# A change to a kernel

A Trainium2 kernel in raw Bass. Each change is traced through the code before it is run; then its result is given, and at the end why.

## The inputs

From the reference program:

~~~python
D_MODEL = 2048
BATCH = 1
SEQ = 256
DEPTH = 1
HEAD_DIM = 128
N_HEADS_DIL = 8
N_HEADS_FOX = 8
D_DIL = N_HEADS_DIL * HEAD_DIM
D_FOX = N_HEADS_FOX * HEAD_DIM
DIL_PATTERNS = ((128, 1), (512, 4), (2048, 16))
MAX_WINDOW = 2048
Q_BLOCK = 128
ROPE_THETA = 500000.0
ROPE_DIM = HEAD_DIM // 4
D_FF = 5632
NORM_EPS = 1e-6
IN_SPLITS = (D_DIL, D_DIL, D_DIL, D_FOX, D_FOX, D_FOX, N_HEADS_FOX, D_MODEL, D_MODEL)
IN_COLS = sum(IN_SPLITS)
kernel_name = "hybrid_dilated_fox_gated_macaron"
_drawn_inputs = setup_inputs
def setup_inputs(seed: int = 0) -> dict:
    key = jax.random.key(seed)
    ks = jax.random.split(key, 20)
    f32 = jnp.float32
    def w(k, shape, fan_in):
        return jax.random.normal(k, shape, f32) * fan_in ** -0.5
    def gain(k):
        return 1.0 + 0.02 * jax.random.normal(k, (DEPTH, D_MODEL), f32)
    return {
        "x": jax.random.normal(ks[0], (BATCH, SEQ, D_MODEL), f32),
        "ffn1_norm": gain(ks[1]),
        "ffn1_w_gate": w(ks[2], (DEPTH, D_MODEL, D_FF), D_MODEL),
        "ffn1_w_up": w(ks[3], (DEPTH, D_MODEL, D_FF), D_MODEL),
        "ffn1_w_down": w(ks[4], (DEPTH, D_FF, D_MODEL), D_FF),
        "mix_norm": gain(ks[5]),
        "w_in": w(ks[6], (DEPTH, D_MODEL, IN_COLS), D_MODEL),
        "b_forget": 4.0 + jax.random.normal(ks[7], (DEPTH, N_HEADS_FOX), f32),
        "b_gate_dil": 0.02 * jax.random.normal(ks[8], (DEPTH, D_MODEL), f32),
        "b_gate_fox": 0.02 * jax.random.normal(ks[9], (DEPTH, D_MODEL), f32),
        "w_proj_dil": w(ks[10], (DEPTH, D_DIL, D_MODEL), D_DIL),
        "w_proj_fox": w(ks[11], (DEPTH, D_FOX, D_MODEL), D_FOX),
        "w_out": w(ks[12], (DEPTH, D_MODEL, D_MODEL), D_MODEL),
        "ffn2_norm": gain(ks[13]),
        "ffn2_w_gate": w(ks[14], (DEPTH, D_MODEL, D_FF), D_MODEL),
        "ffn2_w_up": w(ks[15], (DEPTH, D_MODEL, D_FF), D_MODEL),
        "ffn2_w_down": w(ks[16], (DEPTH, D_FF, D_MODEL), D_FF),
        "final_norm": 1.0 + 0.02 * jax.random.normal(ks[17], (D_MODEL,), f32),
    }
def setup_inputs(seed=0):
    import zlib
    import numpy as np
    out = dict(_drawn_inputs(seed))
    spreads = {}
    factors = {'ffn1_norm': 6.193,
     'mix_norm': 8.0,
     'b_gate_dil': 49.476,
     'b_gate_fox': 47.422,
     'ffn2_norm': 7.144,
     'final_norm': 7.996}
    for name, (base, spread) in spreads.items():
        noise = np.random.default_rng([zlib.crc32(name.encode()), seed]).standard_normal(out[name].shape)
        drawn = base * np.exp(spread * noise) if base else spread * noise
        out[name] = __import__('jax').numpy.asarray(drawn.astype(out[name].dtype))
    for name, factor in factors.items():
        out[name] = (out[name] * factor).astype(out[name].dtype)
    return out
~~~

## The kernel

This version passes the check below. Parts that the changes do not touch are left out, as marked.

~~~python
import numpy as np
import concourse.bass as bass
from concourse import mybir
F32 = mybir.dt.float32
F32R = mybir.dt.float32r
BF16 = mybir.dt.bfloat16
ALU = mybir.AluOpType
ACT = mybir.ActivationFunctionType
AXIS_X = mybir.AxisListType.X
P = 128
SEQ = 256
TT = SEQ // P
D_MODEL = 2048
D_FF = 5632
HEADS = 8
D_MIX = HEADS * P
ROPE_DIM = P // 4
# ... lines 18 to 23 left out
CH = 512
KT = D_MODEL // P
CT = CH // P
NN = D_MODEL // CH
# ... lines 28 to 30 left out
LOADS = 4
FFN_RING, MIX_RING = 6, 4
WIDE, HALF_W, DOWN = 8, 4, 8
FIRST, STEP = 2 * WIDE, 33
FIRST_LOADS, STEP_LOADS = FIRST // 2, 12
STEPS = FF_CHUNKS - 1
FFN_SLABS = FIRST + STEPS * STEP + DOWN
# ... lines 38 to 44 stand in the diff
M_DIRECT_AT, M_DIRECT_GROUP, M_DIRECT_LOADS = (7, 16), 3, (2, 5)
M_PROJ_AT, M_PROJ_LOADS, M_DOWN_AT, MERGE_STEP, MERGE_LOADS = 25, 8, 33, 41, 16
M_FREE = (-6, -4, -2, 0, 5, 7, 9, 14, 16, 18, 23, 25, 27, 29, 31, 33)
M_PAIRS, M_SUMS, M_COMBINED = 3, 12, 5
M_THIRD, M_SPLIT_COUNT = 2, (1, 3, 2)
M_TOKENS_AT = M_PROJ_AT + 3
MERGES = NN - 1
# ... lines 52 to 58 stand in the diff
PAIR_AT, PAIR_GROUPS, PAIR_SLABS = (0, 7, 18), (1, 2, 3), 7
PAIRS = len(PAIR_AT)
DIRECT_AT, DIRECT_GROUP = 14, 0
DOWN_AT = STEP - DOWN
T3, T1, T2, T4 = 0, 1, 2, 3
S1, S2, S3, S4 = 0, 1, 2, 3
PRODUCTS = (("sum", T3), ("gate", 0), ("sum", T1), ("sum", T2), ("up", 1), ("sum", T4), ("gate", 1))
SUM_PLACE = {T3: 0, T2: 0, T1: 1, T4: 1}
SUMS_STEP = 4 * PAIRS
SUMS = SUMS_STEP * STEPS
PAIR_LOADS, DIRECT_LOADS, DOWN_LOADS = ((0, 1), (2, 3), (6, 7)), (4, 5), 8
FREE = (-6, -4, -2, 0, 5, 7, 12, 14, 16, 18, 23, 25)
def step_slab(r):
    for pair, first in enumerate(PAIR_AT):
# ... lines 73 to 78 left out
    for pair, first in enumerate(M_PAIR_AT):
        if first <= r < first + PAIR_SLABS:
            return "paired", pair, r - first
    for d, first in enumerate(M_DIRECT_AT):
# ... lines 83 to 86 left out
F_ROWS = P
C_ID, C_CUM, C_DIL, C_COS, C_SIN, C_TRI, C_END = 0, 128, 384, 768, 832, 896, 1024
def constants():
# ... lines 90 to 99 left out
    for t in range(TT):
        ang = (t * P + p).astype(np.float32)[:, None] * inv_freq[None, :].astype(np.float32)
        at = t * ROPE_DIM
        c[:, C_COS + at:C_COS + at + ROPE_DIM] = np.tile(np.cos(ang), 2)
# ... lines 104 to 106 left out
class Place:
    def __init__(self, start, load, per=0, loads=0, i=None):
        assert load % LOADS == 0 and loads % LOADS == 0
        self.start, self.load, self.per, self.loads, self.i = start, load, per, loads, i
        if start < MIX:
            self.origin, self.ring = 0, FFN_RING
        elif start < FFN2:
            self.origin, self.ring = MIX, MIX_RING
        else:
            self.origin, self.ring = FFN2_ORIGIN, FFN_RING
    def slab(self, offset):
        n = self.start + offset
        return n if self.i is None else self.i * self.per + n
    def slot(self, offset):
        assert self.per % self.ring == 0
        return (self.start + offset - self.origin) % self.ring
    def landed(self, l):
# ... lines 124 to 132 stand in the diff
def first_place(f):
    return Place(FFN_START[f], FFN_LOAD[f])
def step_place(f, s, stride=0, i=None):
    return Place(FFN_START[f] + FIRST + s * STEP, FFN_LOAD[f] + FIRST_LOADS + s * STEP_LOADS,
                 stride * STEP, stride * STEP_LOADS, i)
def last_place(f):
    return Place(FFN_START[f] + LAST, FFN_LOAD[f] + FIRST_LOADS + STEPS * STEP_LOADS)
def build(nc, x, ffn1_norm, ffn1_w_gate, ffn1_w_up, ffn1_w_down, mix_norm, w_in, b_forget,
# ... lines 141 to 148 left out
    in_w, out_w = rows(w_in), rows(w_out)
# ... lines 150 to 152 left out
    def sb(name, shape, dt=F32):
# ... lines 154 to 161 left out
    raw = sb("raw", [P, LOADS, CT, CH])
# ... lines 163 to 166 left out
    hT_lo = sb("hT_lo", [P, CT, SEQ], F32R)
    merge_pairs = nc.alloc_sbuf_tensor_at("merge_pairs", [P, 2, 4, 2, P], F32, offset=hT_at)
    qT_at = nc.sbuf_base
    qT = sb("qT", [P, 2 * HEADS, SEQ])
    kT_at = nc.sbuf_base
    kT = sb("kT", [P, 2 * HEADS, SEQ])
    assert kT_at - qT_at == nc.sbuf_base - kT_at == 2 * HEADS * SEQ * 4
# ... lines 174 to 184 stand in the diff
    merge_lo = nc.alloc_sbuf_tensor_at("merge_lo", [P, 2, 4, 2, P], F32R, offset=v_at + 16 * P * 4)
    merge_at = nc.sbuf_base
    chunk_buf = sb("chunk_buf", [P, TT, CH])
    merge_sum_0 = nc.alloc_sbuf_tensor_at("merge_sum_0", [P, 2, CH], F32, offset=merge_at)
    merge_third = nc.alloc_sbuf_tensor_at("merge_third", [P, 4, 2, P], F32, offset=merge_at)
# ... lines 190 to 193 left out
    gate_buf = sb("gate_buf", [P, 2, TT, CH])
# ... lines 195 to 200 left out
    pair_sums = nc.alloc_sbuf_tensor_at("pair_sums", [P, 4, 2, P], F32, offset=bias_at)
    probs_at = nc.sbuf_base
    partial = sb("partial", [P, 3, CH])
# ... lines 204 to 207 left out
    tab = sb("tab", [P, C_END])
# ... lines 209 to 212 left out
    rope_a = sb("rope_a", [P, TT, CT, ROPE_DIM])
    rope_b_at = nc.sbuf_base
    rope_b = sb("rope_b", [P, TT, CT, ROPE_DIM])
# ... lines 216 to 243 left out
    rstd = sb("rstd", [P, TT])
    rstd_q = sb("rstd_q", [P, TT])
# ... lines 246 to 249 left out
    ps = nc.alloc_psum_tensor("ps", [P, 8, CH], F32)
    A, B, C, T = 0, 2, 4, 6
    SCORES, PROBS_T, QK_T, HEAD_OUT = 4, 5, 6, 7
    M1, M6, M7, M5, GATE, UP1, UP0 = 0, 1, 2, 3, 4, 6, 7
# ... lines 254 to 259 stand in the diff
    def slot_lo(place, offset):
        s = place.slot(offset)
        return w_lo[:, s] if s < MIX_RING else more_lo[:, s - MIX_RING]
    def raw_half(place, offset):
        return raw[:, offset // 2 % LOADS, offset % 2 * 2:offset % 2 * 2 + 2, :]
    def step_source(r):
        kind, pair, o = step_slab(r)
        if kind == "paired":
            what, which = PRODUCTS[o]
            if what == "sum":
                return sums[:, SUM_PLACE[which]], None
            l = PAIR_LOADS[pair][what == "gate"]
# ... lines 272 to 277 stand in the diff
    def merge_source(r):
        kind, which, o = merge_slab(r)
        if kind == "paired":
            what, part = PRODUCTS[o]
            if what == "sum":
                return merge_sums[SUM_PLACE[part]], None
            l = M_PAIR_LOADS[which][what == "gate"]
# ... lines 285 to 287 left out
    ident = tab[:, C_ID:C_ID + P]
    cum = tab[:, C_CUM:C_CUM + 2 * P]
    dil_bias = tab[:, C_DIL:C_DIL + 3 * P]
    def sem(name):
        return nc.alloc_semaphore(name)
    raw_landed = [sem(f"raw_landed{n}") for n in range(LOADS)]
# ... lines 294 to 297 left out
    first_gains_landed = sem("first_gains_landed")
    gains_landed = sem("gains_landed")
    forget_landed = sem("forget_landed")
# ... lines 301 to 306 stand in the diff
    merge_s_lo = sem("merge_s_lo")
    merge_summed = sem("merge_summed")
    merge_m1_copied = sem("merge_m1_copied")
# ... lines 310 to 318 left out
    hi_ready = sem("hi_ready")
    lo_ready = sem("lo_ready")
    slab_done = sem("slab_done")
# ... lines 322 to 331 left out
    rstd_ready = sem("rstd_ready")
# ... lines 333 to 339 left out
    evac = sem("evac")
    rotated = sem("rotated")
    turned = sem("turned")
    qk_raw = sem("qk_raw")
    qk_out = sem("qk_out")
# ... lines 345 to 347 left out
    ft_copied = sem("ft_copied")
# ... lines 349 to 382 left out
    out_ready = [[sem(f"out_ready{t}_{n}") for n in range(NN)] for t in range(TT)]
# ... lines 384 to 386 left out
    COMBINED = 5
    GAINED = {(t, n): TT * n + t + 1 if n < 2 else TT * (1 + t) + n + 1 for n in range(NN) for t in range(TT)}
    HID = {0: 0, "mix": FF_CHUNKS * TT, 1: (FF_CHUNKS + NN) * TT}
# ... lines 390 to 395 stand in the diff
    block = nc.Block()
    with block:
        @block.sync
        def _(sp):
            sp.dma_start(gain_rows[:, :], ffn1_norm.rearrange("l (k p) -> (l k) p", p=P))\
# ... lines 401 to 404 left out
            def load(place, offset, src):
                l = offset // 2
                if place.load + l >= LOADS:
                    sp.wait_ge(lo_ready, place.slab(offset - 2 * LOADS + 2))
                sp.dma_start(raw[:, l % LOADS], src).then_inc(raw_landed[l % LOADS], 16)
            def load_wide(place, offset, w, cols, k_tiles=KT):
                for kk in range(k_tiles // CT):
                    load(place, offset + 2 * kk, w[:, CT * kk:CT * (kk + 1), cols])
# ... lines 413 to 415 left out
            def load_step(place, l, src):
                sp.wait_ge(lo_ready, place.slab(FREE[l]))
                sp.dma_start(raw[:, l % LOADS], src).then_inc(raw_landed[l % LOADS], 16)
            def ffn(f):
                first = first_place(f)
                if f == 0:
                    load_x(0)
                    sp.dma_start(raw[:, 0, 0:2], gate_w[0][:, 0:2, 0:CH]).then_inc(first_half_landed, 16)
                    load_x(1)
                    sp.dma_start(raw[:, 0, 2:4], gate_w[0][:, 2:4, 0:CH]).then_inc(raw_landed[0], 16)
# ... lines 426 to 433 left out
                with sp.Fori(0, STEPS) as i:
# ... lines 435 to 443 left out
                    load_group(PAIR_LOADS[2][0], PAIR_GROUPS[2], up_w)
                    load_group(PAIR_LOADS[2][1], PAIR_GROUPS[2], gate_w)
                    for n in range(NN):
# ... lines 447 to 456 stand in the diff
                    load_wide(place, part * WIDE, in_w, bass.ds(i * CH + (3 + part) * D_MIX, CH))
            def merge(place, n, cols, proj_cols, gd_cols, gf_cols):
                if n is not None:
                    sp.wait_ge(gate_pre, n * (2 * TT))
                for g, b in enumerate((b_gate_dil, b_gate_fox)):
                    sp.dma_start(gate_bias[:, g, :], b[:, cols].broadcast_to([P, CH]))\
# ... lines 463 to 469 left out
            for q in range(MERGES):
                place, n = merge_place(q), q + 1
                gates = (G_COL + D_MODEL + n * CH, G_COL + n * CH)
                sp.wait_ge(gate_pre, n * (2 * TT))
# ... lines 474 to 476 left out
                def load_merge(l, src):
                    sp.wait_ge(lo_ready, place.slab(M_FREE[l]))
                    sp.dma_start(raw[:, l % LOADS], src).then_inc(raw_landed[l % LOADS], 16)
# ... lines 480 to 508 left out
        def scaled(n, t):
            return hidden[:, t] if n % 2 == 0 else partial[:, t]
# ... lines 511 to 514 left out
        def tiles(ap):
            return ap.rearrange("p (k c) -> p k c", c=P)
        @block.tensor
        def _(pe):
            def pe_loop(n):
                return nc.Fori(0, n, engines=(mybir.EngineType.PE,), hint_back_edge=True)
            def slab(place, offset, banks, lhs, k0, first, last):
                hi_w, lo_w = slot_hi(place, offset), slot_lo(place, offset)
                pe.wait_ge(lo_ready, place.slab(offset + 1))
                for j in range(2):
                    for t in range(TT):
                        hi, lo = lhs(k0 + j, t)
                        acc = ps[:, banks[t], :]
                        nc.tensor.matmul(acc, hi, hi_w[:, j], start=first and j == 0, stop=False)
                        nc.tensor.matmul(acc, hi, lo_w[:, j], start=False, stop=False)
                        done = nc.tensor.matmul(acc, lo, hi_w[:, j], start=False,
                                                stop=last and j == 1)
                done.then_inc(slab_done, 1)
            def product(place, offset, bank, lhs, first, last):
                hi_w, lo_w = slot_hi(place, offset), slot_lo(place, offset)
                pe.wait_ge(lo_ready, place.slab(offset + 1))
                acc = ps[:, bank, :]
                for j in range(2):
                    hi, lo = lhs(j)
                    nc.tensor.matmul(acc, hi, hi_w[:, j], start=first and j == 0, stop=False)
                    nc.tensor.matmul(acc, hi, lo_w[:, j], start=False, stop=False)
                    done = nc.tensor.matmul(acc, lo, hi_w[:, j], start=False, stop=last and j == 1)
                done.then_inc(slab_done, 1)
            def of_x(k, t):
                return xT_hi[:, k, tokens(t)], xT_lo[:, k, tokens(t)]
# ... lines 545 to 548 left out
            def wide(place, offset, banks, o):
                slab(place, offset + o, (banks, banks + 1), of_x, 2 * o, o == 0, o == WIDE - 1)
# ... lines 551 to 627 left out
                def of_tile(odd, t):
                    return lambda j: of_x(CT * PAIR_GROUPS[pair] + 2 * j + odd, t)
# ... lines 630 to 634 left out
            def ffn(f, b):
# ... lines 636 to 676 left out
                first = first_place(f)
# ... lines 678 to 689 left out
            def direct_up(place, offset, k0, first, last):
                hi_w, lo_w = slot_hi(place, offset), slot_lo(place, offset)
                pe.wait_ge(lo_ready, place.slab(offset + 1))
                for j in range(2):
                    for t, bank in ((0, UP0), (1, UP1)):
                        hi, lo = of_x(k0 + j, t)
                        acc = ps[:, bank, :]
                        begin = first and j == 0 and t == 1
                        end = last and j == 1 and t == 1
                        nc.tensor.matmul(acc, hi, hi_w[:, j], start=begin, stop=False)
                        nc.tensor.matmul(acc, hi, lo_w[:, j], start=False, stop=False)
                        done = nc.tensor.matmul(acc, lo, hi_w[:, j], start=False, stop=end)
                done.then_inc(slab_done, 1)
            def transpose_qk(t, count, from_sem, from_count):
                pe.wait_ge(from_sem, from_count)
                if t > 0:
                    pe.wait_ge(qk_out, count)
                for k in range(CT):
# ... lines 708 to 713 stand in the diff
                    pe.wait_ge(f_z_ready, TT)
                    pe.wait_ge(qk_out, QK_TILES)
                    pe.wait_ge(tables_round, 3)
                if h == HEADS:
                    pe.wait_ge(qk_out, 2 * QK_TILES)
# ... lines 719 to 725 left out
                if h < HEADS:
                    mm(early, q[:, 0:P], k[:, 0:P], start=True, stop=True)
                    done = mm(late, q[:, P:2 * P], k, start=True, stop=True)
                else:
# ... lines 730 to 735 left out
                    done = mm(diag, ident_b[:, :], tri_b[:, :], start=False, stop=True)
                done.then_inc(scores, 1)
            def sum_forget():
                pe.wait_ge(f_neg_split, 1)
                pe.wait_ge(tables_round, 3)
                for t in range(TT):
                    for part in (f_neg_hi, f_neg_lo):
                        done = nc.tensor.matmul(ps[0:F_ROWS, HEAD_OUT, t * P:SEQ], part[:, t],
                                                cum_r[:, 0:SEQ - t * P], start=t == 0 and part is f_neg_hi,
                                                stop=t == 1 and part is f_neg_lo)
                done.then_inc(f_summed, 1)
# ... lines 747 to 779 left out
            nc.tensor.transpose(ps[:, C, 0:KT], gain_rows[:, :], ident[0:KT, 0:KT]).then_inc(gains_raw, 1)
# ... lines 781 to 788 left out
            def forget_chunk(n):
                acc = ps[0:2 * HEADS, B, 0:SEQ]
                pe.wait_ge(xt_lo, (NN + n + 1) * TT)
                for k in range(n * CT, (n + 1) * CT):
                    nc.tensor.matmul(acc, f_both[:, k], xT_hi[:, k], start=k == 0, stop=False)
                    done = nc.tensor.matmul(acc, f_both[:, k], xT_lo[:, k], start=False, stop=k == KT - 1)
                if n == NN - 1:
                    done.then_inc(ft_done, 1)
            pe.wait_ge(f_split_lo, 1)
# ... lines 798 to 826 stand in the diff
                                                ident[0:2 * HEADS, 0:2 * HEADS]).then_inc(f_done, 1)
                    if e == SUM_FORGET:
                        sum_forget()
                    if part > 0 and o in (2, 4):
                        t = o // 2 - 1
                        transpose_qk(t, QK_TILES + (half * 2 + part - 1) * TT + t, evac,
# ... lines 833 to 843 left out
            for g, banks in enumerate((A, B)):
                pe.wait_ge(evac, 2 * QKV_TILES - (1 - g) * TT)
# ... lines 846 to 866 left out
                def of_tile(p, odd, t):
                    return lambda j: of_x(CT * M_PAIR_GROUPS[p] + 2 * j + odd, t)
# ... lines 869 to 924 left out
        def _(act):
# ... lines 926 to 929 left out
            def round_slab(place, offset):
                if place.start == 0 and offset == 0:
                    act.wait_ge(first_half_landed, 16)
                elif offset % 2 == 0 or place.start == 0 and offset == 1:
                    act.wait_ge(raw_landed[offset // 2 % LOADS], place.landed(offset // 2))
                n = place.start + offset
                if place.origin <= n < place.origin + MIX_RING and n >= MIX:
                    act.wait_ge(slab_done, n - (5 if place.origin == MIX else MIX_RING - 1))
                elif n >= place.origin + place.ring:
                    act.wait_ge(slab_done, place.slab(offset - place.ring + 1))
                nc.scalar.activation(slot_hi(place, offset), raw_half(place, offset),
                                     ACT.Copy).then_inc(hi_ready, 1)
# ... lines 942 to 1089 left out
            def end_down(place):
# ... lines 1091 to 1099 left out
                for t in range(TT):
# ... lines 1101 to 1107 left out
                    for n in (1, 3):
                        act.wait_ge(gained, GAINED[t, n])
                        nc.scalar.activation(y_gain[:, t, chunk(n)], y_gain[:, t, chunk(n)], ACT.Copy,
                                             scale=rstd[:, t:t + 1]).then_inc(out_ready[t][n], 1)
# ... lines 1112 to 1126 left out
            def evacuate(place, offset, part, banks, v_cols):
                act.wait_ge(rstd_ready, 2)
                act.wait_ge(slab_done, place.slab(offset))
                for t in range(TT):
                    dst = chunk_buf[:, t] if part < 2 else v_sb[:, t, v_cols]
                    factor = (rstd_q if part == 0 else rstd)[:, t:t + 1]
                    nc.scalar.activation(dst, ps[:, banks + t], ACT.Copy, scale=factor)\
                      .then_inc(evac, 1)
            def copy_qk(part, heads, t, count):
# ... lines 1136 to 1151 stand in the diff
                    act.wait_ge(head_out, h + 1)
                    nc.scalar.activation(yT_hi[:, h], ps[:, HEAD_OUT, 0:SEQ], ACT.Copy).then_inc(y_hi, 1)
                if 1 <= s <= HEADS:
                    h = h0 + s - 1
                    act.wait_ge(pt_raw, h + 1)
                    nc.scalar.activation(probsT[:, :], ps[:, PROBS_T, 0:3 * P], ACT.Copy)\
                      .then_inc(pt_copied, 1)
                if s < HEADS:
                    h = h0 + s
                    act.wait_ge(rowmax, (h + 1) * TT)
                    for t, cols in enumerate((slice(0, P), slice(P, 3 * P))):
                        source = biased[:, cols] if h < HEADS else ps[:, SCORES, cols]
                        nc.scalar.activation(probs[:, cols], source, ACT.Exp,
                                             bias=neg_max[:, t:t + 1],
                                             accum_out=denom[:, t:t + 1]).then_inc(exped, 1)
            place = mix_place(FOX)
            for c in range(6):
                half, part = divmod(c, 3)
# ... lines 1170 to 1175 stand in the diff
                        act.wait_ge(f_exp, 1)
                        nc.scalar.activation(f_soft[:, :, :], f_soft[:, :, :], ACT.Ln, bias=1.0)\
                          .then_inc(f_soft_ready, 1)
                    if e == SUM_FORGET + 2:
                        act.wait_ge(f_summed, 1)
                        nc.scalar.activation(f_rows[:, :], ps[0:F_ROWS, HEAD_OUT, 0:SEQ],
                                             ACT.Copy).then_inc(f_rows_hi, 1)
# ... lines 1183 to 1196 left out
            def round_merge(q, offset):
# ... lines 1198 to 1203 left out
                src, l = merge_source(offset)
                if l is None:
                    kind, pair, o = merge_slab(offset)
                    act.wait_ge(merge_summed, q * M_SUMS + 4 * pair + PRODUCTS[o][1] + 1)
# ... lines 1208 to 1266 left out
        def _(dve):
            chain = [0]
            def link(done):
                chain[0] += 1
                done.then_inc(small, 1)
                dve.wait_ge(small, chain[0])
            def split_slab(place, offset):
                dve.wait_ge(hi_ready, place.slab(offset + 1))
                nc.vector.tensor_tensor(slot_lo(place, offset), raw_half(place, offset),
                                        slot_hi(place, offset).bitcast(F32), ALU.subtract).then_inc(lo_ready, 1)
# ... lines 1277 to 1497 left out
            def end_down(place):
# ... lines 1499 to 1507 left out
                for t in range(TT):
# ... lines 1509 to 1534 left out
                    for n in (0, 2):
                        dve.wait_ge(gained, GAINED[t, n])
                        nc.vector.tensor_scalar(y_gain[:, t, chunk(n)], y_gain[:, t, chunk(n)],
                                                rstd[:, t:t + 1], None, ALU.mult).then_inc(out_ready[t][n], 1)
            nc.vector.memset(inv_denom[:, :], 0.0).then_inc(added, 2)
            dve.wait_ge(gains_raw, 1)
            nc.vector.tensor_copy(gains[:, 0:KT], ps[:, C, 0:KT]).then_inc(gains_ready, 1)
# ... lines 1542 to 1552 left out
            nc.vector.tensor_copy(gains[:, KT:3 * KT], ps[:, C + 1, 0:2 * KT]).then_inc(gains_ready, 1)
# ... lines 1554 to 1556 left out
            for o in (4, 5):
                split_slab(first_place(0), o)
            for t in range(TT):
                split_x(0, 3, t)
            ffn(0, 0)
            take_mean(1)
# ... lines 1563 to 1589 stand in the diff
                    dve.wait_ge(y_hi, h + 1)
                    nc.vector.tensor_tensor(yT_lo[:, h], ps[:, HEAD_OUT, 0:SEQ], yT_hi[:, h].bitcast(F32),
                                            ALU.subtract).then_inc(y_lo, 1)
                if s < HEADS:
                    h = h0 + s
                    dve.wait_ge(scores, h + 1)
                    if h < HEADS:
                        nc.vector.tensor_tensor(biased[:, :], ps[:, SCORES, 0:3 * P], dil_bias,
                                                ALU.add).then_inc(score_biased, 1)
                        dve.wait_ge(score_biased, h + 1)
                    for t, cols in enumerate((slice(0, P), slice(P, 3 * P))):
                        source = biased[:, cols] if h < HEADS else ps[:, SCORES, cols]
                        nc.vector.tensor_reduce(neg_max[:, t:t + 1], source, AXIS_X,
                                                ALU.max, negate=True).then_inc(rowmax, 1)
            def normalise(h):
                dve.wait_ge(exped, (h + 1) * TT)
                link(nc.vector.reciprocal(inv_denom[:, :], denom[:, :]))
                for t, cols in enumerate((slice(0, P), slice(P, 3 * P))):
                    nc.vector.tensor_scalar(probs[:, cols], probs[:, cols], inv_denom[:, t:t + 1], None,
                                            ALU.mult).then_inc(normed, 1)
            place = mix_place(FOX)
            for e in range(2 * QKV_STEP):
                split_slab(place, e + MIX_RING)
                if e == 1:
                    for t in range(TT):
                        dve.wait_ge(f_done, t + 1)
                        nc.vector.scalar_tensor_tensor(f_part[:, t], ps[:, C + t, HEADS:2 * HEADS],
                                                       rstd[:, t:t + 1], f_bias[:, :], ALU.mult,
                                                       ALU.add).then_inc(f_part_ready, 1)
                        dve.wait_ge(f_part_ready, t + 1)
                        nc.vector.scalar_tensor_tensor(f_z[:, t], ps[:, C + t, 0:HEADS], rstd[:, t:t + 1],
                                                       f_part[:, t], ALU.mult, ALU.add).then_inc(f_z_ready, 1)
# ... lines 1622 to 1845 left out
~~~

## The check

Each version is built for the chip and then run in the instruction-level simulator with its race detector on. The run must end, and the outputs must be finite and agree with the reference within bounds. A version can fail by a data race, a semaphore race, a deadlock, NaN or inf, wrong values, a read of memory that it has not written, or a refusal by the build. The simulator fills memory that was never written with NaN and refuses most reads of bytes that still belong to an earlier tile.

## Change 1, to the kernel above

~~~diff
--- before.py
+++ after.py
@@ -38,7 +38,16 @@
 FFN_LOADS = FIRST_LOADS + STEPS * STEP_LOADS + DOWN // 2
 MIX = FFN_SLABS
 QKV_STEP = 3 * WIDE
-FOX = MIX + 2 * QKV_STEP
+D_SLABS, D_LOADS = (19, 19, 22), 8
+D_PAIRS = len(D_SLABS)
+D_FIRST = tuple(sum(D_SLABS[:c]) for c in range(D_PAIRS))
+D_TOTAL = sum(D_SLABS)
+_QK = (((6, 3, (3, 4)),), ((0, 0, 0), (2, 1, 1), (4, 2, 2)), ((13, 0, 5), (15, 1, 6), (17, 2, 7)))
+_V = (((2, 3, (1, 2)), (11, 2, (4, 5))), ((0, 0, 0), (9, 1, 3)), ((18, 0, 6), (20, 1, 7)))
+D_SEVEN, D_GATE, D_UP = zip(_QK, _QK, _V)
+D_FREE = ((-6, -4, -2, 0, 2, 4, 6, 11), (-6, -4, -2, 0, 2, 4, 6, 11), (-6, -4, -2, 0, 2, 7, 9, 11))
+D_SUMS, D_COMBINED = (0, 4, 8), 5
+FOX = MIX + D_TOTAL
 MERGE = FOX + 2 * QKV_STEP
 MERGE_FIRST = 2 * WIDE + 2 * HALF_W
 M_PAIR_AT, M_PAIR_GROUPS, M_PAIR_LOADS = (0, 9, 18), (0, 1, 2), ((0, 1), (3, 4), (6, 7))
@@ -52,7 +61,8 @@
 MERGE_LAST = MERGE + MERGE_FIRST + MERGES * MERGE_STEP
 FFN2 = MERGE_LAST + DOWN
 FFN2_ORIGIN = FFN2 - (FFN2 - MIX) % MIX_RING
-MIX_LOADS = (MERGE + MERGE_FIRST - MIX) // 2 + MERGES * MERGE_LOADS + DOWN // 2
+DIL_LOADS = D_PAIRS * D_LOADS
+MIX_LOADS = DIL_LOADS + (MERGE + MERGE_FIRST - FOX) // 2 + MERGES * MERGE_LOADS + DOWN // 2
 FFN_START = (0, FFN2)
 FFN_LOAD = (0, FFN_LOADS + MIX_LOADS)
 LAST = FIRST + STEPS * STEP
@@ -124,9 +134,20 @@
         n = ((self.load + l) // LOADS + 1) * 16
         return n if self.i is None else self.i * (self.loads // LOADS * 16) + n
 def mix_place(start, per=0, i=None):
-    return Place(start, FFN_LOADS + (start - MIX) // 2, per, per // 2, i)
+    return Place(start, FFN_LOADS + (DIL_LOADS + (start - FOX) // 2 if start >= FOX else 0), per, per // 2, i)
+def dil_place(c):
+    return Place(MIX + D_FIRST[c], FFN_LOADS + c * D_LOADS)
+def dil_slab(e):
+    c = max(c for c in range(D_PAIRS) if D_FIRST[c] <= e)
+    r = e - D_FIRST[c]
+    for s, (first, group, loads) in enumerate(D_SEVEN[c]):
+        if first <= r < first + PAIR_SLABS:
+            return c, r, ("paired", s, r - first)
+    for first, group, l in D_GATE[c] + D_UP[c]:
+        if first <= r < first + 2:
+            return c, r, ("direct", l, r - first)
 def merge_place(q):
-    load = FFN_LOADS + (MERGE + MERGE_FIRST - MIX) // 2 + q * MERGE_LOADS
+    load = FFN_LOADS + DIL_LOADS + (MERGE + MERGE_FIRST - FOX) // 2 + q * MERGE_LOADS
     return Place(MERGE + MERGE_FIRST + q * MERGE_STEP, load)
 def last_merge_place():
     return Place(MERGE_LAST, merge_place(MERGES).load)
@@ -174,11 +195,19 @@
     yT_hi = nc.alloc_sbuf_tensor_at("yT_hi", [P, 2 * HEADS, SEQ], F32R, offset=qT_at)
     yT_lo = nc.alloc_sbuf_tensor_at("yT_lo", [P, 2 * HEADS, SEQ], F32R, offset=kT_at)
     sums = nc.alloc_sbuf_tensor_at("sums", [P, 2, 2, CH], F32, offset=qT_at)
+    fox_half = HEADS * SEQ * 4
+    dil_sums = nc.alloc_sbuf_tensor_at("dil_sums", [P, 2, 2, CH], F32, offset=qT_at + fox_half)
+    third_hi = nc.alloc_sbuf_tensor_at("third_hi", [P, 4, 2, P], F32R, offset=kT_at + fox_half)
+    third_lo = nc.alloc_sbuf_tensor_at("third_lo", [P, 4, 2, P], F32R, offset=kT_at + fox_half + 8 * P * 4)
+    assert 2 * 2 * CH * 4 * 2 == 2 * 8 * P * 4 * 2 == 2 * fox_half
     pair_at, pair_size = qT_at + 4 * CH * 4, 8 * PAIRS * P * 4
     pair_hi = nc.alloc_sbuf_tensor_at("pair_hi", [P, 4, 2 * PAIRS, P], F32R, offset=pair_at)
     pair_lo = nc.alloc_sbuf_tensor_at("pair_lo", [P, 4, 2 * PAIRS, P], F32R, offset=pair_at + pair_size)
     v_at = nc.sbuf_base
     v_sb = sb("v_sb", [P, TT, 2 * D_MIX])
+    second_hi = nc.alloc_sbuf_tensor_at("second_hi", [P, 4, 2, P], F32R, offset=v_at + D_MIX * 4)
+    second_lo = nc.alloc_sbuf_tensor_at("second_lo", [P, 4, 2, P], F32R, offset=v_at + 3 * D_MIX * 4)
+    assert 8 * P == D_MIX
     more_hi = nc.alloc_sbuf_tensor_at("more_hi", [P, 2, 2, CH], F32R, offset=v_at)
     more_lo = nc.alloc_sbuf_tensor_at("more_lo", [P, 2, 2, CH], F32R, offset=v_at + 4 * CH * 4)
     merge_hi = nc.alloc_sbuf_tensor_at("merge_hi", [P, 2, 4, 2, P], F32R, offset=v_at)
@@ -254,6 +283,8 @@
     DOWN_BANKS = (0, 2, 6, 4)
     FIRST_UP = 4
     PART_M1, PART_U3, PART_U2 = 0, 1, 2
+    D_GATES, D_M1, D_M6, D_M7, D_M5, D_UP1, D_UP0 = 0, 2, 3, 4, 5, 6, 7
+    DIL_TOKENS = {3: (third_hi, third_lo), 2: (second_hi, second_lo)}
     def slot_hi(place, offset):
         s = place.slot(offset)
         return w_hi[:, s] if s < MIX_RING else more_hi[:, s - MIX_RING]
@@ -272,6 +303,15 @@
             return raw[:, l % LOADS, which::2, :], l
         l = DIRECT_LOADS[o // 2] if kind == "direct" else DOWN_LOADS + o // 2
         return raw[:, l % LOADS, o % 2 * 2:o % 2 * 2 + 2, :], l
+    def dil_source(e):
+        c, r, (kind, which, o) = dil_slab(e)
+        if kind == "paired":
+            what, part = PRODUCTS[o]
+            if what == "sum":
+                return dil_sums[:, SUM_PLACE[part]], None
+            l = D_SEVEN[c][which][2][what == "gate"]
+            return raw[:, l % LOADS, part::2, :], l
+        return raw[:, which % LOADS, o * 2:o * 2 + 2, :], which
     merge_sums = (merge_sum_0[:, :, :], merge_sum_1[:, :, :])
     def third_sums(x):
         return x[:, :, :].rearrange("p (g a b) c -> p g a b c", a=2, b=2)[:, 0:3, :, 0, P:2 * P]
@@ -301,6 +341,12 @@
     gate_bias_landed = sem("gate_bias_landed")
     final_gain_landed = sem("final_gain_landed")
     stored = sem("stored")
+    dil_s_ready = sem("dil_s_ready")
+    dil_s_hi = sem("dil_s_hi")
+    dil_s_lo = sem("dil_s_lo")
+    dil_summed = sem("dil_summed")
+    dil_m1_copied = sem("dil_m1_copied")
+    dil_combined = sem("dil_combined")
     merge_x_ready = sem("merge_x_ready")
     merge_s_ready = sem("merge_s_ready")
     merge_s_hi = sem("merge_s_hi")
@@ -390,6 +436,7 @@
     QK_TILES = 2 * 2 * TT
     QKV_TILES = 3 * 2 * TT
     SUM_FORGET = 6
+    DIL_TURNS = ((), (0, 1, 3, 4), (0, 1, 4, 6))
     DIL_SLOTS = {4 + 4 * s: s for s in range(HEADS + 2)}
     FOX_SLOTS = {2 * s: s for s in range(HEADS + 2)}
     last_merge = last_merge_place()
@@ -447,10 +494,20 @@
                         load_step(place, DOWN_LOADS + n, down_w[f][:, bass.ds(i * CT, CT), n * CH:(n + 1) * CH])
                 load_down(last_place(f), 0, down_w[f], slice((FF_CHUNKS - 1) * CT, FF_CHUNKS * CT))
             ffn(0)
-            with sp.Fori(0, 2) as i:
-                place = mix_place(MIX, QKV_STEP, i)
-                for part in range(3):
-                    load_wide(place, part * WIDE, in_w, bass.ds(i * CH + part * D_MIX, CH))
+            for c in range(D_PAIRS):
+                place = dil_place(c)
+                gate_col, up_col = (c * CH, D_MIX + c * CH) if c < 2 else (2 * D_MIX, 2 * D_MIX + CH)
+                loads = {}
+                for first, group, (up_l, gate_l) in D_SEVEN[c]:
+                    loads[up_l], loads[gate_l] = (group, up_col), (group, gate_col)
+                for col, slabs in ((gate_col, D_GATE[c]), (up_col, D_UP[c])):
+                    for first, group, l in slabs:
+                        loads[l] = (group, col)
+                for l in range(D_LOADS):
+                    group, col = loads[l]
+                    sp.wait_ge(lo_ready, place.slab(D_FREE[c][l]))
+                    sp.dma_start(raw[:, l % LOADS], in_w[:, CT * group:CT * (group + 1), col:col + CH])\
+                      .then_inc(raw_landed[l % LOADS], 16)
             with sp.Fori(0, 2) as i:
                 place = mix_place(FOX, QKV_STEP, i)
                 for part in range(3):
@@ -708,6 +765,69 @@
                     done = nc.tensor.transpose(ps[:, QK_T, k * P:(k + 1) * P],
                                                chunk_buf[:, t, k * P:(k + 1) * P], ident)
                 done.then_inc(qk_raw, 1)
+            def transpose_dil(n):
+                part, t = n // TT, n % TT
+                pe.wait_ge(dil_combined, (part // 2 + 1) * D_COMBINED)
+                pe.wait_ge(rotated, 2 * (part + 1))
+                if n > 0:
+                    pe.wait_ge(qk_out, n)
+                source = gate_buf[:, part % 2, t if part % 2 == 0 else 1 - t]
+                for k in range(CT):
+                    done = nc.tensor.transpose(ps[:, QK_T, k * P:(k + 1) * P],
+                                               source[:, k * P:(k + 1) * P], ident)
+                done.then_inc(qk_raw, 1)
+            def dil_pair(c):
+                place = dil_place(c)
+                def of_sums(group, s):
+                    hi, lo = DIL_TOKENS[group]
+                    return lambda j: (hi[:, s, j], lo[:, s, j])
+                def of_tile(group, odd, t):
+                    return lambda j: of_x(CT * group + 2 * j + odd, t)
+                def gate_slab(r, group, o):
+                    slab(place, r, (D_GATES, D_GATES + 1), of_x, CT * group + 2 * o, r == 0, False)
+                def up_slab(r, group, o):
+                    hi_w, lo_w = slot_hi(place, r), slot_lo(place, r)
+                    pe.wait_ge(lo_ready, place.slab(r + 1))
+                    for j in range(2):
+                        for t, bank in ((0, D_UP0), (1, D_UP1)):
+                            hi, lo = of_x(CT * group + 2 * o + j, t)
+                            acc = ps[:, bank, :]
+                            begin = r == D_UP[c][0][0] and j == 0 and t == 1
+                            end = r == D_SLABS[c] - 1 and j == 1
+                            nc.tensor.matmul(acc, hi, hi_w[:, j], start=begin, stop=False)
+                            nc.tensor.matmul(acc, hi, lo_w[:, j], start=False, stop=False)
+                            done = nc.tensor.matmul(acc, lo, hi_w[:, j], start=False, stop=end)
+                    done.then_inc(slab_done, 1)
+                def seven_slab(s, group, o):
+                    bank, lhs = ((D_M7, of_sums(group, S3)), (D_M1, of_tile(group, 0, 0)),
+                                 (D_M5, of_sums(group, S1)), (D_M6, of_sums(group, S2)),
+                                 (D_UP0, of_sums(group, S4)), (D_GATES + 1, of_tile(group, 1, 1)),
+                                 (D_GATES, of_tile(group, 1, 0)))[o]
+                    if s == 0 and o == 0:
+                        pe.wait_ge(ft_copied, 1)
+                    if o == 0:
+                        pe.wait_ge(dil_s_lo, 1 if group == 3 else 2)
+                    if s == 0 and o == 4:
+                        pe.wait_ge(dil_combined, c * D_COMBINED)
+                    product(place, D_SEVEN[c][s][0] + o, bank, lhs, s == 0 and bank > D_GATES + 1,
+                            s == len(D_SEVEN[c]) - 1 and bank != D_UP0)
+                if c > 0:
+                    pe.wait_ge(dil_combined, c * D_COMBINED - 1)
+                for r in range(D_SLABS[c]):
+                    for first, group, l in D_GATE[c]:
+                        if first <= r < first + 2:
+                            gate_slab(r, group, r - first)
+                    for first, group, l in D_UP[c]:
+                        if first <= r < first + 2:
+                            up_slab(r, group, r - first)
+                    for s, (first, group, loads) in enumerate(D_SEVEN[c]):
+                        if first <= r < first + PAIR_SLABS:
+                            seven_slab(s, group, r - first)
+                    if c == 0 and r == 1:
+                        forget_chunk(2)
+                        forget_chunk(3)
+                    if r in DIL_TURNS[c]:
+                        transpose_dil((c - 1) * 2 * TT + DIL_TURNS[c].index(r))
             def head_scores(h):
                 q, k = qT[:, h, :], kT[:, h, :]
                 if h == 0:
@@ -798,29 +918,21 @@
             for n in range(2):
                 forget_chunk(n)
             transpose_x(1, NN - 1)
-            for i in range(2):
-                place = mix_place(MIX + i * QKV_STEP)
-                for part, banks in enumerate((A, B, C)):
-                    if i == 0 and part == 1:
-                        pe.wait_ge(ft_copied, 1)
-                    for o in range(WIDE):
-                        wide(place, part * WIDE, banks, o)
-                        if i == 0 and part == 0 and o == 1:
-                            forget_chunk(2)
-                            forget_chunk(3)
-                        if part > 0 and o in (2, 4):
-                            t = o // 2 - 1
-                            transpose_qk(t, i * (2 * TT) + ((part - 1) * TT + t), rotated, i * 4 + 2 * part)
+            for c in range(D_PAIRS):
+                dil_pair(c)
             place = mix_place(FOX)
             for c in range(6):
                 half, part = divmod(c, 3)
                 banks = A if c % 2 == 0 else B
-                pe.wait_ge(evac, QKV_TILES + (c - 1) * TT)
+                if c == 0:
+                    pe.wait_ge(dil_combined, D_PAIRS * D_COMBINED - 1)
+                else:
+                    pe.wait_ge(evac, QKV_TILES + (c - 1) * TT)
                 for o in range(WIDE):
                     e = c * WIDE + o
                     wide(place, c * WIDE, banks, o)
                     if e == 1:
-                        pe.wait_ge(evac, QKV_TILES)
+                        pe.wait_ge(dil_combined, D_PAIRS * D_COMBINED)
                         pe.wait_ge(ft_copied, 1)
                         for t in range(TT):
                             nc.tensor.transpose(ps[:, C + t, 0:2 * HEADS], f_T[:, tokens(t)],
@@ -1136,16 +1248,50 @@
                 act.wait_ge(qk_raw, count + 1)
                 nc.scalar.activation((qT, kT)[part][:, heads, tokens(t)], tiles(ps[:, QK_T]),
                                      ACT.Copy).then_inc(qk_out, 1)
-            with act.Fori(0, 2) as i:
-                place = mix_place(MIX, QKV_STEP, i)
-                for part, banks in enumerate((A, B, C)):
-                    for o in range(WIDE):
-                        round_slab(place, part * WIDE + o + MIX_RING)
-                        if part > 0 and o in (2, 4):
-                            t = o // 2 - 1
-                            copy_qk(part - 1, bass.ds(i * CT, CT), t, i * (2 * TT) + ((part - 1) * TT + t))
-                        if o == WIDE - 1:
-                            evacuate(place, (part + 1) * WIDE, part, banks, bass.ds(i * CH, CH))
+            def round_dil(e):
+                if e >= D_TOTAL:
+                    round_slab(mix_place(FOX), e - D_TOTAL)
+                    return
+                c, r, (kind, which, o) = dil_slab(e)
+                place = dil_place(c)
+                src, l = dil_source(e)
+                if l is None:
+                    act.wait_ge(dil_summed, D_SUMS[c] + 4 * which + PRODUCTS[o][1] + 1)
+                else:
+                    act.wait_ge(raw_landed[l % LOADS], place.landed(l))
+                act.wait_ge(slab_done, place.slab(r - MIX_RING + 1))
+                nc.scalar.activation(slot_hi(place, r), src, ACT.Copy).then_inc(hi_ready, 1)
+            def round_tokens_of(group, count):
+                act.wait_ge(dil_s_ready, count)
+                nc.scalar.activation(DIL_TOKENS[group][0][:, :, :, :], pair_sums[:, :, :, :],
+                                     ACT.Copy).then_inc(dil_s_hi, 1)
+            def evacuate_dil(c, up):
+                act.wait_ge(rstd_ready, 2)
+                act.wait_ge(dil_combined, c * D_COMBINED + 4 + up)
+                factor = rstd if c == 2 or up else rstd_q
+                for t in range(TT):
+                    src = gate_buf[:, up, 1 - t if up else t]
+                    dst = v_sb[:, t, up * CH:(up + 1) * CH] if c == 2 else src
+                    nc.scalar.activation(dst, src, ACT.Copy, scale=factor[:, t:t + 1]).then_inc(evac, 1)
+            for e in range(D_TOTAL):
+                round_dil(e + MIX_RING)
+                c, r, _ = dil_slab(e)
+                place = dil_place(c)
+                last = D_SEVEN[c][-1][0]
+                if c == 0 and r == 1:
+                    round_tokens_of(3, 1)
+                if c == 1 and r == 4:
+                    round_tokens_of(2, 2)
+                if c > 0 and r == 0:
+                    evacuate_dil(c - 1, 1)
+                if r in DIL_TURNS[c]:
+                    n = (c - 1) * 2 * TT + DIL_TURNS[c].index(r)
+                    copy_qk(n // TT % 2, slice((c - 1) * CT, c * CT), n % TT, n)
+                if r == last + 3:
+                    act.wait_ge(slab_done, place.slab(last + 2))
+                    nc.scalar.activation(partial[:, PART_M1], ps[:, D_M1], ACT.Copy).then_inc(dil_m1_copied, 1)
+                if r == last + PAIR_SLABS + 1:
+                    evacuate_dil(c, 0)
             def attend(s, h0):
                 if s >= 2:
                     h = h0 + s - 2
@@ -1170,6 +1316,8 @@
                 for o in range(WIDE):
                     e = c * WIDE + o
                     round_slab(place, e + MIX_RING)
+                    if e == 0:
+                        evacuate_dil(D_PAIRS - 1, 1)
                     if e == 1:
                         act.wait_ge(f_abs_ready, 1)
                         nc.scalar.activation(f_soft[:, :, :], f_abs[:, :, :], ACT.Exp).then_inc(f_exp, 1)
@@ -1563,27 +1711,110 @@
             take_rstd(1)
             dve.wait_ge(ft_done, 1)
             nc.vector.tensor_copy(f_T[:, :], ps[0:2 * HEADS, B, 0:SEQ]).then_inc(ft_copied, 1)
-            def rotate(count, turn):
-                dve.wait_ge(evac, count)
-                heads = chunk_buf[:, :, :].rearrange("p t (h c) -> p t h c", c=P)
+            def rotate(n):
+                dve.wait_ge(evac, (n + 1) * TT)
+                heads = gate_buf[:, n % 2].rearrange("p t (h c) -> p t h c", c=P)
                 both = heads[:, :, :, 0:ROPE_DIM]
-                shape = [P, TT, CT, ROPE_DIM]
-                cos, sin = (tab[:, c:c + TT * ROPE_DIM].rearrange("p (t c) -> p t c", t=TT).unsqueeze(2)
-                            .broadcast_to(shape) for c in (C_COS, C_SIN))
-                nc.vector.tensor_tensor(rope_a[:, :, :, :], both, cos, ALU.mult).then_inc(turned, 1)
-                nc.vector.tensor_tensor(rope_b[:, :, :, :], both, sin, ALU.mult).then_inc(turned, 1)
-                dve.wait_ge(turned, turn)
+                shape = [P, CT, ROPE_DIM]
+                for t in range(TT):
+                    at = t if n % 2 == 0 else 1 - t
+                    cos, sin = (tab[:, c + t * ROPE_DIM:c + (t + 1) * ROPE_DIM].unsqueeze(1).broadcast_to(shape)
+                                for c in (C_COS, C_SIN))
+                    nc.vector.tensor_tensor(rope_a[:, at], both[:, at], cos, ALU.mult).then_inc(turned, 1)
+                    nc.vector.tensor_tensor(rope_b[:, at], both[:, at], sin, ALU.mult).then_inc(turned, 1)
+                dve.wait_ge(turned, (n + 1) * 2 * TT)
                 nc.vector.tensor_tensor(heads[:, :, :, 0:HALF], rope_a[:, :, :, 0:HALF],
                                         rope_b[:, :, :, HALF:ROPE_DIM], ALU.add).then_inc(rotated, 1)
                 nc.vector.tensor_tensor(heads[:, :, :, HALF:ROPE_DIM], rope_a[:, :, :, HALF:ROPE_DIM],
                                         rope_b[:, :, :, 0:HALF], ALU.add).then_inc(rotated, 1)
-            with dve.Fori(0, 2) as i:
-                place = mix_place(MIX, QKV_STEP, i)
-                for o in range(QKV_STEP):
-                    split_slab(place, o + MIX_RING)
-                    if o in (WIDE - 1, 2 * WIDE - 1):
-                        part = o // WIDE
-                        rotate(i * (3 * TT) + (part + 1) * TT, i * 4 + (part + 1) * 2)
+            def dil_sum(c, s, which):
+                place, at, (up_l, gate_l) = dil_place(c), D_SEVEN[c][s][0], D_SEVEN[c][s][2]
+                up, gate = raw[:, up_l % LOADS], raw[:, gate_l % LOADS]
+                done = D_SUMS[c] + 4 * s
+                out = dil_sums[:, SUM_PLACE[which]]
+                if which == T3:
+                    dve.wait_ge(lo_ready, place.slab(at - 2))
+                    dve.wait_ge(raw_landed[up_l % LOADS], place.landed(up_l))
+                    made = nc.vector.tensor_tensor(out, up[:, 1::2, :], up[:, 0::2, :], ALU.subtract)
+                if which == T1:
+                    dve.wait_ge(lo_ready, place.slab(at - 1))
+                    dve.wait_ge(raw_landed[gate_l % LOADS], place.landed(gate_l))
+                    made = nc.vector.tensor_tensor(out, up[:, 0::2, :], gate[:, 0::2, :], ALU.subtract)
+                if which == T2:
+                    dve.wait_ge(lo_ready, place.slab(at + 1))
+                    dve.wait_ge(dil_summed, done + T3 + 1)
+                    made = nc.vector.tensor_tensor(out, dil_sums[:, SUM_PLACE[T3]], gate[:, 0::2, :], ALU.add)
+                if which == T4:
+                    dve.wait_ge(lo_ready, place.slab(at + 3))
+                    dve.wait_ge(dil_summed, done + T2 + 1)
+                    made = nc.vector.tensor_tensor(out, gate[:, 1::2, :], dil_sums[:, SUM_PLACE[T2]], ALU.subtract)
+                made.then_inc(dil_summed, 1)
+            def split_dil(e):
+                if e >= D_TOTAL:
+                    split_slab(mix_place(FOX), e - D_TOTAL)
+                    return
+                c, r, (kind, which, o) = dil_slab(e)
+                place = dil_place(c)
+                if kind == "paired" and o in (1, 2, 4):
+                    dil_sum(c, which, {1: T1, 2: T2, 4: T4}[o])
+                for s, (first, group, loads) in enumerate(D_SEVEN[c]):
+                    if r + 1 == first:
+                        dil_sum(c, s, T3)
+                dve.wait_ge(hi_ready, place.slab(r + 1))
+                nc.vector.tensor_tensor(slot_lo(place, r), dil_source(e)[0],
+                                        slot_hi(place, r).bitcast(F32), ALU.subtract).then_inc(lo_ready, 1)
+            def sum_tokens_of(group, count):
+                x0, x1 = (tiles(scaled(group, t)) for t in range(TT))
+                link(nc.vector.tensor_tensor(pair_sums[:, S1], x1[:, 0::2], x1[:, 1::2], ALU.add))
+                nc.vector.tensor_tensor(pair_sums[:, S3], x0[:, 0::2], x1[:, 0::2], ALU.subtract)
+                link(nc.vector.tensor_tensor(pair_sums[:, S2], pair_sums[:, S1], x0[:, 0::2], ALU.subtract))
+                nc.vector.tensor_tensor(pair_sums[:, S4], x0[:, 1::2], pair_sums[:, S2],
+                                        ALU.subtract).then_inc(dil_s_ready, 1)
+                dve.wait_ge(dil_s_ready, count)
+            def split_tokens_of(group, count):
+                dve.wait_ge(dil_s_hi, count)
+                hi, lo = DIL_TOKENS[group]
+                nc.vector.tensor_tensor(lo[:, :, :, :], pair_sums[:, :, :, :], hi[:, :, :, :].bitcast(F32),
+                                        ALU.subtract).then_inc(dil_s_lo, 1)
+            for e in range(D_TOTAL):
+                split_dil(e + MIX_RING)
+                c, r, _ = dil_slab(e)
+                place, merged, last = dil_place(c), c * D_COMBINED, D_SEVEN[c][-1][0]
+                u3, u2 = partial[:, PART_U3], partial[:, PART_U2]
+                if c == 0 and r == 0:
+                    sum_tokens_of(3, 1)
+                if c == 0 and r == 2:
+                    split_tokens_of(3, 1)
+                if c == 1 and r == 3:
+                    dve.wait_ge(dil_s_lo, 1)
+                    sum_tokens_of(2, 2)
+                if c == 1 and r == 5:
+                    split_tokens_of(2, 2)
+                if c > 0 and r == 1:
+                    rotate(2 * c - 1)
+                if r == last + 4:
+                    dve.wait_ge(dil_m1_copied, c + 1)
+                    dve.wait_ge(slab_done, place.slab(last + 4))
+                    nc.vector.tensor_tensor(u2, ps[:, D_M6], partial[:, PART_M1], ALU.add).then_inc(dil_combined, 1)
+                    dve.wait_ge(dil_combined, merged + 1)
+                    nc.vector.tensor_tensor(u3, ps[:, D_M7], u2, ALU.add).then_inc(dil_combined, 1)
+                if r == last + 6:
+                    dve.wait_ge(dil_combined, merged + 2)
+                    if c > 0:
+                        dve.wait_ge(qk_out, c * 2 * TT)
+                    nc.vector.tensor_tensor(gate_buf[:, 1], ps[:, D_M5:D_M5 + 1].broadcast_to([P, TT, CH]),
+                                            partial[:, PART_U3:PART_U2 + 1], ALU.add).then_inc(dil_combined, 1)
+                if r == last + PAIR_SLABS:
+                    dve.wait_ge(slab_done, place.slab(last + PAIR_SLABS))
+                    nc.vector.tensor_tensor(gate_buf[:, 0], ps[:, D_GATES:D_GATES + TT],
+                                            partial[:, PART_M1:PART_U3 + 1], ALU.add).then_inc(dil_combined, 1)
+                if c < 2 and r == last + PAIR_SLABS + 3:
+                    rotate(2 * c)
+                if r == D_SLABS[c] - 1:
+                    dve.wait_ge(slab_done, place.slab(D_SLABS[c]))
+                    dve.wait_ge(dil_combined, merged + 3)
+                    nc.vector.tensor_tensor(gate_buf[:, 1], ps[:, D_UP1:D_UP1 + TT], gate_buf[:, 1],
+                                            ALU.add).then_inc(dil_combined, 1)
             def attend(s, h0):
                 if s >= 2:
                     h = h0 + s - 2
~~~

### Trace

1. The hunks, in order.
 - Constants: `D_SLABS = (19, 19, 22)`, three column pairs of dilated Q, K, V by a seven-product scheme; `FOX = MIX + 60` where it was `MIX + 48`.
 - `MIX_LOADS`, `mix_place`, `dil_place`, `dil_slab`, `merge_place`: load and slab numbering.
 - SBUF aliases `dil_sums`, `third_*` (upper halves of `qT`, `kT`), `second_*` (inside `v_sb`).
 - Bank names 0, 2 to 7; `dil_source`; six semaphores; `DIL_TURNS`.
 - sync loads; PE `transpose_dil`, `dil_pair`; FOX waits; ACT `round_dil`, `evacuate_dil`; DVE `rotate`, `dil_sum`, `split_dil`, combines.

2. Numbering. Pair 0 covers direct 0-1, 2-3, 4-5, seven 6-12, direct 13-18: 19 slabs. Pair 1 covers 0-1, seven 2-8, 9-10, seven 11-17 in `_V`'s order only for c=2. `D_SEVEN, D_GATE, D_UP = zip(_QK, _QK, _V)` transposes the triples: D_SEVEN = (_QK[0], _QK[0], _V[0]), D_GATE = (_QK[1], _QK[1], _V[1]), D_UP likewise. So c=0 and 1 use gate at 0, 2, 4, seven at 6-12, up at 13, 15, 17: 19. c=2 uses gate 0, seven 2-8, gate 9, seven 11-17, up 18, 20: 22. The ranges are gapless. FOX-MIX = 60, a multiple of 4, so `slot` stays in phase with MIX_RING = 4. Loads number 24, a multiple of 4, so `Place`'s assert holds. FFN2_ORIGIN shifts by 12 slabs, again whole rings.

3. Loads cover l = 0..7. c=0: seven (3,4), gate 0, 1, 2, up 5, 6, 7. c=2: seven (1,2) and (4,5), gate 0 and 3, up 6, 7. Group coverage for the gate columns in c=2: 3, 2, 0, 1; for up: 3, 2, 0, 1. In c=0: gate 0, 1, 2, 3; up 3, 0, 1, 2. Complete.

4. Are raw slots free at `D_FREE`? For c=0, load 4 reuses slot 0 (load 0, slabs 0-1): needs 2, given 2. Load 5 reuses slot 1 (slabs 2-3): 4. Load 6 reuses slot 2: 6. Load 7 reuses slot 3, held by up load 3 of the seven: T3 reads it, T1 reads up even rows, slab o=4 (up 1) reads it directly at slab 10, done when lo_ready reaches 11; given 11. The next pair's load 0 uses slot 0, held by load 4 (gate), last read at slab 12; `-6` gives lo_ready 13 of 19. Closed. Load 1 at -4: previous slabs 13-14 done, count 15. For c=2 load 5 reuses slot 1 (load 1, up of the first seven, last slab 6): given 7. Load 6 reuses slot 2 (gate, slab 8): 9. Load 7 reuses slot 3 (load 3, slabs 9-10): 11. FOX's first load reuses load 4 (second seven's up, last at slab 15, count 16); its generic wait is `slab(offset-2*LOADS+2)` = FOX-6, count 16 of 22. Its second reuses load 5 (gate, slab 17, count 18), wait FOX-4 = 18. Both close.

5. Are raw reads by the sums ordered? T3 is issued when r+1 == first, before that slab's lo: it waits `lo_ready >= slab(at-2)`, guarding buffer 0 of `dil_sums` (last T2 of an earlier seven, slab at-6 at most). For the second seven in c=2, at=11: previous T2 at slab 5, T4 at slab 7; T1 at at+2 overwrites buffer 1 with lo_ready ≥ 10. T2 overwrites T3 in place at lo_ready ≥ at+1, with T3's lo split complete. T4 overwrites T1 after at+3, where T1 (o=2) has been split. `PRODUCTS` order is T3, gate, T1, T2, up, T4, gate; T1 is made at o=1, T2 at o=2, T4 at o=4. ACT waits counts `D_SUMS + 4*which + part + 1`, parts 0..3 ordered T3, T1, T2, T4. D_SUMS 0, 4, 8, and c=2 second seven gives 12..15. These agree.

6. `dil_sums` lies in `qT`'s upper 8192 bytes (2*2*512*4). `copy_qk` writes heads 0..7 of `qT`: slice (c-1)*4..c*4 with 256 tokens, lower 8192 bytes only. `third_*` takes the two halves of `kT`'s upper part. FOX's later turns write the upper halves after FOX starts; those come behind FOX evacuations, after all dil slabs. `v_sb` is [P, 2, 2048]: row 0 columns 1024-2047 are `second_hi`, row 1's upper half `second_lo`; dil V writes columns 0-1023. FOX V comes later. First write of `third_hi` at c=0 r=1 and read on PE after `dil_s_lo`; the FFN aliases of that area are `sums` (first 8 KiB of `qT`) and `pair_hi` and `pair_lo` from qT+8192: 8*PAIRS*P*4 = 12288 each, ending at qT+32768, the end of `kT`. These overlap `dil_sums` and `third_*`. FFN1's last paired products finished before its closing DOWN slabs; `third_hi` waits through `dil_s_ready` behind x work derived from FFN1's output, and `dil_sums`' T3 waits lo_ready of MIX slab 4, which follows PE slot reuse. Closed.

7. PSUM, pair 0. Banks 0, 1 gates; T3 into bank 4, formerly C, 5 M5, 6 and 7 UP. `forget_chunk(2)` and (3) use B = bank 2 at r=1, and D_M1 = 2 starts only after `ft_copied`, waited at s==0,o==0. Does transpose_x use bank 6? It runs in order before, with its readers' xt copies; D_UP1 = 6 is first written by `up_slab` at r=13, and `QK_T` = 6 by c=1. Head-of-pair waits: c>0 waits `dil_combined >= 5c-1`, covering gates evacuated (the fourth increment) before bank 0 is restarted. Bank 3..5 are rewritten from r=6 of pair 1 on: the M6, M7, M5 reads are increments 1 to 3, covered. D_UP0 is written at o=4 after 5c.

8. Bank 6 in pair 1: `transpose_dil` at r 0, 1, 3, 4 waits `dil_combined >= (part//2+1)*5`, `rotated >= 2*(part+1)`, then `qk_out >= n`. Bank 6 was UP1 of pair 0, read by the fifth increment: closed. D_UP1 next starts at r=13, after the copies? PE has no explicit qk_out wait for the fourth turn, but the gate_buf[1] combine at DVE r=last+6 waits `qk_out >= c*4`; PE's `up_slab` at r=13 waits lo_ready of slab 13, whose split DVE issues at e=9 in pair 1, before r=12. However ACT rounds slab 13 in `round_dil(e+4)` at e=9, queued after `copy_qk` at r=4. ACT is FIFO and increments on completion; hi_ready for slab 13 follows it, DVE then PE. In c=2 turns end at r=6, same argument.

9. UP start flags. `begin = r == D_UP[c][0][0] and j == 0 and t == 1` sets start only on D_UP1 (6). D_UP0 (7) opens at `product(..., s == 0 and bank > D_GATES + 1` at o=4 with bank 7, start true. Seven precedes up in both shapes. D_UP0's stop is in the last up slab. Gates start at r=0 and stop on the last seven's o=5/6. The M banks start at s==0 and stop at the last s. Closed.

10. Algebra. S1 = x1e+x1o, S3 = x0e-x1e, S2 = S1-x0e, S4 = x0o-S2; weights even rows 0::2, T1 = up_e-gate_e, T3 = up_o-up_e... `raw_half` for gate `part::2` gives o=1 even rows, o=6 odd rows. Products M1 = x0e·gate_e, M2 = x0o·gate_o (to bank 0), M7 = S3·T3, M5 = S1·T1, M6 = S2·T2, S4·up_o into UP0, x1o... o=5 is T4 with of_tile(1,1) = x1o into bank 1. Winograd: C11 = M1+M2; U2 = M1+M6; U3 = U2+M7; C12 = U2+M5+S4·B22; C21 = U3 - x1o·T4' with T4' = T2-B21, the code's T4 = gate_o-T2, so plus; C22 = U3+M5. The gate combine adds `partial[0:2]` = M1, U3 to banks 0, 1: right. `gate_buf[:,1]` gets M5+(U3,U2) with banks (UP1, UP0): row 0 is token tile 1, matching `1 - t`.

11. Partial reuse: PART_M1 of pair c+1 is copied at last+3, waiting only slab_done(last+2). ACT has earlier run `evacuate_dil(c, 0)`, which waits `dil_combined >= 5c+4`, so the gate combine read it. `u2`'s rewrite is DVE after DVE reads with increments waited. In-place `gate_buf[:,1]` waits merged+3; but increment 4 lies between and same-queue order puts 4 after 3, each on DVE completion.

12. `gate_buf[:,0]` rewrite in pair 1 at r=13 must follow transposes of part 0 (n=0,1), covered by `qk_out >= 4` at r=12. Pair 2 waits 8 at r=17. `evacuate_dil(c,0)` writes gate_buf[0] while DVE writes gate_buf[1]: disjoint. `evac` counts: pairs 0,1 give 8, V 4: total 12 = QKV_TILES. `rotate(n)` waits (n+1)*2: Q0 → 2, then n=1 at c=1 r=1 → 4, after evacuate at c=1 r=0. rotate(0) at last+10 = r 16, pair 0. `rotate` reads rope buffers rewritten across calls; the prior `heads` adds are DVE reads incrementing `rotated`, and rope rewrites follow on the same engine behind later evac waits that need ACT after DVE's increment 4 or 5, which DVE issues after the adds and which covers them; that closes write-after-read.

13. Deadlock. PE at c=1 r=0 needs rotated 2 (DVE c=0 r=16) and r=3 needs rotated 4 (DVE c=1 r=1). ACT `round_dil` lookahead is four slabs, so DVE at e waits hi of e+4, needing PE slab e done. PE's slab 3 of pair 1 precedes its turn. DVE at r=1 first splits slab 5, needing PE slab 1 and ACT r=1, whose `copy_qk` n=1 needs PE r=1's turn with rotated 2: available. rotate(1) then allows PE r=3. At c=1 r=3 DVE sum 2 reads `pair_sums`; `scaled(2)` is hidden, `scaled(3)` is partial, whose overwrite by PART_M1 at c=0 r=9 touches partial[:,0] after the r=0 read through `dil_s_ready`. Group 2's source is `hidden[:, t]`, still intact unless later x work rewrites it; no printed line does. `pair_sums` overwrite waits `dil_s_lo` 1. PE c=0 `dil_s_lo` 2 for c=1 group 3? In c=1 group is 3, waits 1. c=2's second seven has group 2, waits 2. Closed.

14. `pair_sums` sits at `bias_at`; its other tenants there are not printed, and forget bias or gate bias loads come later or earlier out of view. FOX start: bank 0, 1 wait increment 14; C banks (4, 5) wait 15; FOX c=1 writes B = 2, 3 after `evac >= 12`, behind `evacuate_dil(2, 1)` at e=0 and hence 15. FOX turns use `transpose_qk` on bank 6 after e≥10; UP1 read by 15. QK counts start at QK_TILES = 8, which the two pairs supply.

15. The forecast. Slab order, thresholds, flags and the Winograd signs agree. The riskiest new access is the reuse of bank 6 for turns and UP1; the `dil_combined` wait in `transpose_dil` and ACT's FIFO order of `copy_qk` before the hi of a later slab close it. No failure was found, and the remaining exposure is the left-out aliases at `bias_at`. A pass is expected.

Verdict before the run: it passes the check (chance of passing: 71 in 100).

### Result

The version passed the check. It also gave the right result on a Trainium2 chip.

## Why change 1 passed

A near version failed with a data race:

~~~text
PsumBankConflict: PSUM bank conflict (core 0): DVE READ(ps) and the earlier PE WRITE(ps) both use PSUM bank 6, partitions 0-31, and nothing orders them: the earlier instruction is PE instruction #3396 and engine DVE is only synchronized with PE instructions through #3380.
Prior Instruction I-2838 :  PE Matmult out=[dt.float32@ps_set+3456:[[4096, 128], [1, 128]]] in=[dt.float32@tab_set:[[1024, 128], [1, 128]], dt.float32@gate_buf_set+384:[[2048, 128], [1, 128]]] start_tensor_calc=True stop_tensor_calc=True is_transpose=True tile_size=(128, 128) tile_position=(0, 0)  update:S[qk_raw]++1
[cut]
~~~

From that version to this one:

~~~diff
--- before.py
+++ after.py
@@ -768,4 +768,5 @@
             def transpose_dil(n):
                 part, t = n // TT, n % TT
+                pe.wait_ge(dil_combined, (part // 2 + 1) * D_COMBINED)
                 pe.wait_ge(rotated, 2 * (part + 1))
                 if n > 0:
~~~

The riskiest point is PSUM bank 6, which is both `D_UP1` and `QK_T`. At the end of a pair DVE reads it in `ps[:, D_UP1:D_UP1 + TT]`, the fifth `dil_combined` increment. PE's first turn of the next pair writes it in `transpose_dil`.

Nothing else orders the two. The head of pair 1 waits only for `c * D_COMBINED - 1`, which is 4. `rotated` reaches 2 from `rotate(0)`, issued at r = 16 of pair 0, before the fifth combine at r = 18.

In this version `pe.wait_ge(dil_combined, (part // 2 + 1) * D_COMBINED)` asks for 5 in pair 1 and 10 in pair 2.

The near version lacks that line. Its message names a transpose into `ps_set+3456` (6 × 512 + 384, bank 6, k = 3) from `gate_buf_set+384`, and a DVE read of bank 6. DVE knows PE only through #3380. Sixteen instructions on, 12 matmuls of slab r = 0 and 4 transposes, stands #3396, so the DVE read is likely pair 0's last combine.

The rule is the message's: two engines on one bank need an order. The Trainium skill's PSUM page states the same by bank and quadrant. The near version on a chip: not run.

The trace in hindsight. The forecast was right. Step 8 decided it: it names the wait for five and the `D_UP1` read before the turn.

Step 5 is false in "gives 12..15": 8 + 4 + part + 1 gives 13 to 16. Step 2's "Pair 1 covers 0-1, seven 2-8" is false: pair 1 has its seven at 6-12, as the same step then says. Step 10 says "raw_half for gate"; the code there is `dil_source`.

Step 13's claim on `hidden` and step 14's on `bias_at` rested on left-out lines. The simulator run raised no race there, which settles it for the checker; the chip run shows only a right result.

To carry over. When a PSUM bank doubles as accumulator and transpose target, check that the engine writing it next waits for the last reader's own increment or for one that cannot be met before it, and not for an earlier increment or another semaphore that can be met before it.
